# A change to a kernel

A Trainium2 kernel in raw Bass. Each change is traced through the code before it is run; then its result is given, and at the end why.

## The inputs

From the reference program:

~~~python
D_MODEL = 1024
BATCH = 1
SEQ = 512
DEPTH = 2
CTX_LEN = 256
GRID_W = 64
Q_BLOCK = 128
RET_CHUNK = 128
ROPE_BASE = 10000.0
NORM_EPS = 1e-6
N_MOD = 6
RET_HEADS = 4
RET_DK = 128
RET_DV = 256
RET_DECAY_START = 5.0
RET_BWD_OFFSET = 0.5
MLA_HEADS = 8
MLA_Q_RANK = 256
MLA_KV_RANK = 256
MLA_NOPE = 64
MLA_ROPE = 32
MLA_V = 128
GQA_HEADS = 8
GQA_KV_HEADS = 2
GQA_HD = 128
FFN_HIDDEN = ((8 * D_MODEL + 3 * 256 - 1) // (3 * 256)) * 256
RET_W = RET_HEADS * RET_DV
MLA_W = MLA_HEADS * MLA_V
GQA_W = GQA_HEADS * GQA_HD
N_BRANCH = 3
IN_SIZES = (
    RET_HEADS * RET_DK,
    RET_HEADS * RET_DK,
    RET_W,
    RET_W,
    MLA_Q_RANK,
    MLA_KV_RANK,
    MLA_ROPE,
    GQA_W,
    GQA_KV_HEADS * GQA_HD,
    GQA_KV_HEADS * GQA_HD,
    N_BRANCH * D_MODEL,
)
IN_DIM = sum(IN_SIZES)
kernel_name = 'hybrid_ret_mla_gqa_dit_trunk'
_drawn_inputs = setup_inputs
def setup_inputs(seed: int = 0) -> dict:
    key = jax.random.key(seed)
    ks = jax.random.split(key, 22)
    f32 = jnp.float32
    D = D_MODEL
    def normal(k, shape, s=1.0):
        return jax.random.normal(k, shape, f32) * s
    def dense(k, shape, fan_in, gain=1.0):
        return jax.random.normal(k, shape, f32) * (gain * fan_in ** -0.5)
    def norm_gain(k, shape):
        return 1.0 + 0.02 * jax.random.normal(k, shape, f32)
    return {
        'x': normal(ks[0], (BATCH, SEQ, D)),
        'c': normal(ks[1], (BATCH, D)),
        'ctx': normal(ks[2], (BATCH, CTX_LEN, D)),
        'c_ctx': normal(ks[3], (D,)),
        'w_mod': dense(ks[4], (DEPTH, D, N_MOD * D), D, 0.5),
        'b_mod': normal(ks[5], (DEPTH, N_MOD * D), 0.02),
        'g_mix': norm_gain(ks[6], (DEPTH, D)),
        'w_in': dense(ks[7], (DEPTH, D, IN_DIM), D),
        'g_mla_q': norm_gain(ks[8], (DEPTH, MLA_Q_RANK)),
        'g_mla_kv': norm_gain(ks[9], (DEPTH, MLA_KV_RANK)),
        'w_mla_qb': dense(ks[10], (DEPTH, MLA_Q_RANK, MLA_HEADS * (MLA_NOPE + MLA_ROPE)), MLA_Q_RANK),
        'w_mla_kvb': dense(ks[11], (DEPTH, MLA_KV_RANK, MLA_HEADS * (MLA_NOPE + MLA_V)), MLA_KV_RANK),
        'g_gqa_q': norm_gain(ks[12], (DEPTH, GQA_HD)),
        'g_gqa_k': norm_gain(ks[13], (DEPTH, GQA_HD)),
        'w_ret_o': dense(ks[14], (DEPTH, RET_W, D), RET_W),
        'w_mla_o': dense(ks[15], (DEPTH, MLA_W, D), MLA_W),
        'w_gqa_o': dense(ks[16], (DEPTH, GQA_W, D), GQA_W),
        'w_out': dense(ks[17], (DEPTH, D, D), D),
        'g_ffn': norm_gain(ks[18], (DEPTH, D)),
        'w_ffn_in': dense(ks[19], (DEPTH, D, 2 * FFN_HIDDEN), D),
        'w_ffn_out': dense(ks[20], (DEPTH, FFN_HIDDEN, D), FFN_HIDDEN),
        'g_final': norm_gain(ks[21], (D,)),
    }
def setup_inputs(seed=0):
    import zlib
    import numpy as np
    out = dict(_drawn_inputs(seed))
    spreads = {}
    factors = {'g_mix': 8.0,
     'g_mla_q': 8.0,
     'g_mla_kv': 8.0,
     'w_mla_qb': 2.944,
     'g_gqa_q': 8.0,
     'g_gqa_k': 8.0,
     'g_ffn': 6.684,
     'g_final': 2.743}
    for name, (base, spread) in spreads.items():
        noise = np.random.default_rng([zlib.crc32(name.encode()), seed]).standard_normal(out[name].shape)
        drawn = base * np.exp(spread * noise) if base else spread * noise
        out[name] = jnp.asarray(drawn.astype(out[name].dtype))
    for name, factor in factors.items():
        out[name] = (out[name] * factor).astype(out[name].dtype)
    return out
~~~

## The kernel

This version passes the check below. Parts that the changes do not touch are left out, as marked.

~~~python
from contextlib import ExitStack
import numpy as np
import concourse.bass as bass
from concourse import mybir
F32 = mybir.dt.float32
F32R = mybir.dt.float32r
ALU = mybir.AluOpType
ACT = mybir.ActivationFunctionType
AX = mybir.AxisListType
P = 128
D = 1024
LAT = 512
CTX = 256
TOK = LAT + CTX
DEPTH = 2
KT = D // P
# ... lines 17 to 19 left out
RET_HEADS, RET_DK, RET_DV = 4, 128, 256
MLA_HEADS, MLA_RANK, MLA_NOPE, MLA_ROPE, MLA_V = 8, 256, 64, 32, 128
MLA_QK = MLA_NOPE + MLA_ROPE
RKT = MLA_RANK // P
GQA_HEADS, GQA_KV, GQA_HD = 8, 2, 128
FFN = 2816
FT = FFN // P
# ... lines 27 to 35 stand in the diff
NCONST = 4
O_RQ = 0
O_RK = O_RQ + RET_HEADS * RET_DK
O_RV = O_RK + RET_HEADS * RET_DK
O_RG = O_RV + RET_HEADS * RET_DV
# ... lines 41 to 45 left out
O_GV = O_GK + GQA_KV * GQA_HD
O_GATE = O_GV + GQA_KV * GQA_HD
G_LAYER = 2 * KT + 2 * RKT + 2
G_FINAL = DEPTH * G_LAYER
NGAIN = G_FINAL + KT
DEC1 = LAT + 3 * P
DEC2 = LAT + P
DEC = DEC1 + DEC2
def add(a, b, times=1):
    out = dict(a)
    for name, n in b.items():
        out[name] = out.get(name, 0) + n * times
# ... lines 58 to 64 stand in the diff
LAG = {"s_rinv": 1, "s_pn": 1, "t_ready": 2, "t_hi": 2, "t_lo": 2, "y_ready": 2, "y_hi": 2, "y_lo": 2}
def attention(nq, first=0, last=0):
    out = {name: nq for name in ("s_ready", "s_max", "s_nm", "s_exp")}
    for name, lag in LAG.items():
        out[name] = (nq // 2 if name[0] == "y" else nq) + lag * (last - first)
# ... lines 70 to 75 left out
def plan():
    phases, now = [], {"f_lo": 2, "y_lo": 1, "m_add": 1}
    def phase(kind, layer, turns, per, once=(), **args):
        nonlocal now
        once = dict(once)
        phases.append(dict(kind=kind, layer=layer, turns=turns, per=per, base=dict(now), once=once, **args))
        now = add(add(now, once), per, turns)
    for layer in range(DEPTH):
        full = layer < DEPTH - 1
        nt = TOK if full else LAT
        nq = nt // P
        units = 8 if full else 6
# ... lines 88 to 92 left out
        phase("mods", layer, 0, {}, {"mod": 1 + layer}, gains=range(1 + layer))
        summed = {"sq_used": 1, "n_std": 1, "n_rstd": 1, "n_diag": 1, "n_bc": 1}
        if layer:
            phase("summed", layer, 0, {}, summed, nt=TOK)
        phase("norm", layer, 0, {}, norm, nt=TOK, first=True)
        phase("mla_in", layer, 0, {}, total(
            {"chunk": 6, "free0": 3, "free1": 2, "v_stat": 2, "v_std": 2, "v_rstd": 2,
# ... lines 100 to 126 stand in the diff
        phase("out", layer, KT // 2, total({"chunk": 2, "free0": 1, "free1": 1}, sums, *[VECTOR] * (2 * nmod)),
              nt=nt, kt=KT, mod=2, nmod=nmod, j0=5 * KT, home=0, sums=True)
        if layer == 0:
            phase("mods", layer, 0, {}, {"mod": 1}, gains=(1,))
        phase("summed", layer, 0, {}, summed, nt=nt)
        phase("norm", layer, 0, {}, norm, nt=nt, first=False)
        for g, (t0, n) in enumerate(GROUPS):
            phase("ffn", layer, n // 2, {"chunk": 4, "free0": 2, "free1": 2, "f_hi": 2, "f_lo": 2},
                  nt=nt, paired=g == 0)
            nmod = 2 - 2 * layer
# ... lines 137 to 148 left out
    def __init__(self, ph, i=0, end=False):
# ... lines 150 to 152 left out
    def v(self, name, k=0):
        per = self.per.get(name, 0)
        at = self.base.get(name, 0) + k
        return at + self.i * per if per else at
# ... lines 157 to 160 left out
class Tiles:
    def __init__(self, at, ka, nq, first):
        self.at, self.ka, self.nq, self.first = at, ka, nq, first
    def v(self, name, m):
        n = self.nq // 2 if name[0] == "y" else self.nq
        return self.at.v(name, self.ka * n + m + 1 + (0 if self.first else LAG.get(name, 0)))
    def steps(self, last):
# ... lines 168 to 170 left out
    def prob(self, m):
# ... lines 172 to 184 left out
def build(nc, a):
    ctx = ExitStack()
    with ctx:
# ... lines 188 to 190 left out
        def sem(name):
            if name not in sems:
                sems[name] = ctx.enter_context(nc.semaphore(name))
            return sems[name]
        at = (nc.sbuf_base + 31) // 32 * 32
# ... lines 196 to 198 left out
        at = (nc.sbuf_base + 31) // 32 * 32
        early = nc.alloc_sbuf_tensor_at("early", [P, EARLY, CH], F32, offset=at)
        hh, hl = sb("hh", [P, KT, TOK], F32R), sb("hl", [P, KT, TOK], F32R)
        at = (nc.sbuf_base + 31) // 32 * 32
        yh, yl = sb("yh", [P, KT, TOK], F32R), sb("yl", [P, KT, TOK], F32R)
        side = nc.alloc_sbuf_tensor_at("side", [P, KT, TOK], F32, offset=at)
        raw = sb("raw", [P, 2, CH])
        wh, wl = sb("wh", [P, 2, CH], F32R), sb("wl", [P, 2, CH], F32R)
        kh, kl = sb("kh", [P, TOK], F32R), sb("kl", [P, TOK], F32R)
        qh, ql = sb("qh", [P, TOK], F32R), sb("ql", [P, TOK], F32R)
        q2h, q2l = sb("q2h", [P, TOK], F32R), sb("q2l", [P, TOK], F32R)
        vh, vl = sb("vh", [P, 2, TOK], F32R), sb("vl", [P, 2, TOK], F32R)
        tmp = sb("tmp", [P, 3, TOK])
        prob = sb("prob", [P, 4, TOK])
        pth, ptl = sb("pth", [P, 6, 2 * P], F32R), sb("ptl", [P, 6, 2 * P], F32R)
        rope = sb("rope", [P, 2, LAT])
        at = (nc.sbuf_base + 31) // 32 * 32
        fence = sb("fence", [P, DEC + 8])
        dec = nc.alloc_sbuf_tensor_at("dec", [P, DEC], F32, offset=at)
# ... lines 218 to 235 left out
        ps = ctx.enter_context(nc.psum_tensor("ps", [P, 8 * LAT], F32))
        BANK = LAT
        def home(kind, i, k=0):
# ... lines 239 to 244 left out
        def pair(slot):
            return ps[:, 2 * BANK * slot:2 * BANK * slot + TOK]
# ... lines 247 to 252 left out
        FOLD = (6 * BANK, 7 * BANK)
        vh_f = vh[:, :, :].rearrange("p a b -> p (a b)")
# ... lines 255 to 262 stand in the diff
        @block.sync
        def _(sp):
# ... lines 265 to 277 left out
        def _(act):
            def split(at, k):
                s = at.slot(k)
                act.wait_ge(sem(f"raw_in{s}"), at.half(k) * 16)
                used = at.v("chunk", k - 1)
                if not isinstance(used, int) or used > 0:
                    act.wait_ge(sem("product"), used)
                act.activation(wh[:, s, :], raw[:, s, :], ACT.Copy).then_inc(sem("w_hi"), 1)
            def plain(at, kc, slot, dst, rows=P, nt=TOK):
                act.wait_ge(sem("product"), at.v("chunk", kc + 1))
                act.activation(dst[0:rows, 0:nt], pair(slot)[0:rows, 0:nt], ACT.Copy).then_inc(sem("e_hi"), 1)
            def std(at, k, nt, n, rows=P):
                act.wait_ge(sem("v_stat"), at.v("v_stat", k + 1))
                act.activation(tmp[0:rows, 2, 0:nt], pair(AUX)[0:rows, 0:nt], ACT.Sqrt, bias=eps[0:rows, :],
                               scale=1.0 / n).then_inc(sem("v_std"), 1)
            def roped(at, kc, kv, kf, slot, dst, rows, r0, nt, scale=1.0, before=lambda: None):
                act.wait_ge(sem("product"), at.v("chunk", kc + 1))
                act.wait_ge(sem("v_lo"), at.v("v_lo", kv))
                act.activation(tmp[0:rows, 0, 0:nt], pair(slot)[0:rows, 0:nt], ACT.Copy,
                               scale=scale).then_inc(sem(f"free{slot}"), 1)
                before()
                act.wait_ge(sem("v_full"), at.v("v_full", kf + 1))
                act.activation(dst[r0:rows, 0:nt], tmp[r0:rows, 0, 0:nt], ACT.Copy).then_inc(sem("v_hi"), 1)
# ... lines 301 to 305 left out
            def attend(at, ka, nt, scale, home, fill=lambda n: None, first=False, last=False):
                c = Tiles(at, ka, nt // P, first)
                for n in range(c.steps(last)):
                    if n < c.nq:
# ... lines 310 to 315 left out
                        act.activation(prob[:, c.prob(n), 0:w], ps[:, s0:s0 + w], ACT.Exp, bias=nm[:, n:n + 1],
                                       scale=scale(n), accum_out=rs[:, n:n + 1]).then_inc(sem("s_exp"), 1)
# ... lines 318 to 321 left out
                    if c.has(m):
                        st = c.span(m)
                        act.wait_ge(sem("t_ready"), c.v("t_ready", m))
                        act.activation(pth[:, 0:st, (m % 2) * P:(m % 2) * P + P],
                                       ps[:, TRANS:TRANS + st * P].rearrange("p (s q) -> p s q", q=P),
                                       ACT.Copy).then_inc(sem("t_hi"), 1)
            def y_hi(c, b, home):
                col = 2 * P * (b % (c.nq // 2))
# ... lines 330 to 348 stand in the diff
                q, pieces, k, v = mla_steps(nt // P, raws)
                ck = c0 + 1 + raws
                def fill(n):
                    if query and n == q:
                        split(at, c0 + 1)
                        act.wait_ge(sem("product"), at.v("chunk", c0 + 1))
                        act.wait_ge(sem("v_lo"), at.v("v_lo", kp))
                        act.activation(tmp[:, 0, 0:nt], pair(0)[:, 0:nt], ACT.Copy).then_inc(sem("free0"), 1)
                    for j, steps in enumerate(pieces):
# ... lines 358 to 364 stand in the diff
                    if query and n == k:
                        act.wait_ge(sem("k_ready"), at.v("k_ready", kp + 1))
                        act.activation(keys[par][0][0:MLA_NOPE, :], pair(0)[0:MLA_NOPE, :], ACT.Copy).then_inc(
# ... lines 368 to 373 left out
            def gqa_query(at, c0, f0, kq, kg, par, nt, layer, raws=GQA_RAWS, query=True):
                col = layer * G_LAYER + 2 * KT + 2 * RKT
                qs, pieces = gqa_steps(nt // P, raws)
                def fill(n):
# ... lines 378 to 383 left out
                        act.wait_ge(sem("product"), at.v("chunk", c0 + 1))
                        act.wait_ge(sem("v_lo"), at.v("v_lo", kq))
                        act.activation(tmp[:, 0, 0:nt], pair(0)[:, 0:nt], ACT.Copy, scale=gains[:, col:col + 1])
                        act.activation(tmp[:, 2, 0:nt], pair(0)[:, 0:nt], ACT.Square).then_inc(sem("free0"), 1)
                    if query and n == 2:
                        act.wait_ge(sem("v_stat"), at.v("v_stat", kq + 1))
                        act.activation(qsc[:, par, 0:nt // P], ps[:, QSUM:QSUM + nt // P], ACT.Sqrt,
                                       bias=eps[:, :], scale=1.0 / GQA_HD).then_inc(sem("v_std"), 1)
                    if query and n == 3:
                        act.wait_ge(sem("v_full"), at.v("v_full", kq + 1))
                        act.activation(queries[par][0][:, 0:nt], tmp[:, 0, 0:nt], ACT.Copy).then_inc(
# ... lines 395 to 401 stand in the diff
                    sem("m_in"), 16)
            def mod_row(at, km):
                act.wait_ge(sem("m_prod"), at.v("m_prod", km + 1))
                act.activation(tmp[:, 2, (km % 2) * P:(km % 2 + 1) * P], ps[:, ROW:ROW + P],
                               ACT.Copy).then_inc(sem("m_row"), 1)
            def root(at, n, dst, src):
                if at.v("chunk") < NCHUNK:
# ... lines 409 to 429 left out
            for ph in PHASES:
# ... lines 431 to 466 left out
                            act.wait_ge(sem("product"), at.v("chunk", 2 * j + k + 1))
                            if j:
                                act.wait_ge(sem("v_lo"), at.v("v_lo", 2))
# ... lines 470 to 478 left out
                                           ACT.Copy).then_inc(sem("v_hi"), 1)
# ... lines 480 to 483 left out
                        sem("v_hi"), 1)
                elif kind in ("mla_first", "gqa_first"):
                    head, scale = heads(ph)
# ... lines 487 to 491 left out
                elif kind in ("mla", "gqa"):
                    head, scale = heads(ph)
# ... lines 494 to 500 left out
                elif kind in ("mla_last", "gqa_last"):
                    head, scale = heads(ph)
                    attend(at, 0, nt, scale(1), home(kind, MLA_HEADS // 2 - 1, 1),
                           head(at, 0, 0, 0, 0, 0, query=False), last=True)
                elif kind == "gqa_in":
                    act.wait_ge(sem("free1"), at.v("free1"))
                    act.dma_start(rope[:, :, :], a["rope"][0]).then_inc(sem("tab_in"), 16)
                    for j in range(GQA_KV):
                        split(at, 2 * j + 1)
                        act.wait_ge(sem("product"), at.v("chunk", 2 * j + 1))
                        act.wait_ge(sem("v_lo"), at.v("v_lo", j))
                        act.activation(tmp[:, 0, :], pair(0)[:, :], ACT.Copy)
                        act.activation(tmp[:, 1, :], pair(0)[:, :], ACT.Square).then_inc(sem("free0"), 1)
                        split(at, 2 * j + 2)
                        act.wait_ge(sem("product"), at.v("chunk", 2 * j + 2))
                        act.activation(prob[:, 0, :], pair(1)[:, :], ACT.Copy).then_inc(sem("free1"), 1)
                        std(at, j, TOK, GQA_HD)
                        act.wait_ge(sem("vt"), at.v("vt", j + 1))
                        act.activation(vh[:, j, :], pair(1)[:, :], ACT.Copy).then_inc(sem("vt_hi"), 1)
                        act.wait_ge(sem("v_full"), at.v("v_full", j + 1))
# ... lines 521 to 527 stand in the diff
                            if ph["nmod"]:
                                mod_load(2 * i + (ph["j0"] + k))
                            split(t, k + 1)
                            act.wait_ge(sem("g_in"), t.v("g_in", k + 1) * 16)
# ... lines 532 to 538 stand in the diff
                    act.wait_ge(sem("v_lo"), at.v("v_lo"))
                    load_gate(at, 0, ph["g0"])
                    with act.Fori(0, turns - 1) as i:
                        turn(i)
# ... lines 543 to 548 stand in the diff
                        act.dma_start(dec[:, :], a["dec"][bass.ds(i, 1)].rearrange("a p n -> (a p) n")).then_inc(
# ... lines 550 to 576 stand in the diff
                            act.wait_ge(sem("rs_sd"), t.v("rs_sd", u + 1))
                            if u >= 3:
                                act.wait_ge(sem("rs_used"), t.v("rs_used", u - 2))
                            act.activation(pth_f[:, (u % 3) * LAT:(u % 3) * LAT + w], prob[:, u % 3, 0:w],
                                           ACT.Copy).then_inc(sem("rs_hi"), 1)
                        act.wait_ge(sem("rs_used"), t.v("rs_used", units))
                        for e in range(2):
# ... lines 584 to 590 stand in the diff
                        for e in range(2):
                            act.wait_ge(sem("v_full"), t.v("v_full", 3 + e))
                            act.activation(yh[:, bass.ds(2 * i + e, 1), 0:nt], prob[:, e, 0:nt],
                                           ACT.Copy).then_inc(sem("v_hi"), 1)
# ... lines 595 to 598 left out
                    act.wait_ge(sem("mg_add"), at.v("mg_add"))
# ... lines 600 to 633 left out
                            act.wait_ge(sem("product"), t.v("chunk", 2 * k + 1))
                            act.wait_ge(sem("free1"), t.v("free1", k - 1))
                            act.activation(tmp[:, k, 0:nt], pair(0)[:, 0:nt], ACT.Silu).then_inc(sem("free0"), 1)
                            split(t, 2 * k + 2)
                            act.wait_ge(sem("free1"), t.v("free1", k + 1))
# ... lines 639 to 650 left out
        def _(dve):
            def split(at, k):
                s = at.slot(k)
                dve.wait_ge(sem("w_hi"), at.v("chunk", k + 1))
                dve.tensor_tensor(wl[:, s, :], raw[:, s, :], wh[:, s, :].bitcast(F32), ALU.subtract).then_inc(
                    sem("w_lo"), 1)
# ... lines 657 to 664 left out
            def roped(at, kv, kp, slot, kfree, hi, lo, r0, nt):
                dve.wait_ge(sem(f"free{slot}"), at.v(f"free{slot}", kfree))
                cosine(at, r0)
                sine(at, kp, r0)
                dve.wait_ge(sem("v_full"), at.v("v_full", kv[1] + 1))
                dve.wait_ge(sem("v_hi"), at.v("v_hi", kv[0] + 1))
                dve.tensor_tensor(lo[r0:P, 0:nt], tmp[r0:P, 0, 0:nt], hi[r0:P, 0:nt].bitcast(F32),
                                  ALU.subtract).then_inc(sem("v_lo"), 1)
# ... lines 673 to 718 left out
                                  ALU.add).then_inc(sem("v_full"), 1)
            def query_lo(at, kv, par, nt):
                dve.wait_ge(sem("v_full"), at.v("v_full", kv + 1))
                dve.wait_ge(sem("v_hi"), at.v("v_hi", kv + 1))
                dve.tensor_tensor(queries[par][1][:, 0:nt], tmp[:, 0, 0:nt],
                                  queries[par][0][:, 0:nt].bitcast(F32), ALU.subtract).then_inc(
                    sem("v_lo"), 1)
# ... lines 726 to 731 left out
                        dve.wait_ge(sem("free0"), at.v("free0", f0 + 1))
# ... lines 733 to 756 left out
                        dve.wait_ge(sem("free0"), at.v("free0", f0 + 1))
# ... lines 758 to 778 left out
                                  ALU.add).then_inc(sem("m_add"), 1)
# ... lines 780 to 786 left out
            for ph in PHASES:
# ... lines 788 to 794 left out
                                      ALU.add).then_inc(sem("m_add"), 1)
                elif kind == "mods":
                    dve.wait_ge(sem("m_add"), at.v("m_add"))
# ... lines 798 to 841 left out
                elif kind == "mla_in":
                    for j, nt_j in enumerate((TOK if layer < DEPTH - 1 else LAT, TOK)):
# ... lines 844 to 847 left out
                        for k in range(RKT):
                            col = g0 + 2 * KT + j * RKT + k
# ... lines 850 to 854 left out
                            dve.wait_ge(sem("v_hi"), at.v("v_hi", 2 * j + k + 1))
                            dve.tensor_tensor(ranks[:, j, 1, k, 0:nt_j], tmp[:, k, 0:nt_j],
                                              ranks[:, j, 0, k, 0:nt_j].bitcast(F32), ALU.subtract).then_inc(
                                sem("v_lo"), 1)
# ... lines 859 to 864 left out
                    dve.wait_ge(sem("v_hi"), at.v("v_hi", 6))
                    dve.tensor_tensor(k2l[rows, :], tmp[rows, 0, :], k2h[rows, :].bitcast(F32),
                                      ALU.subtract).then_inc(sem("v_lo"), 1)
                elif kind in ("mla_first", "gqa_first"):
                    head, scale = heads(ph)
# ... lines 870 to 874 left out
                elif kind in ("mla", "gqa"):
                    head, scale = heads(ph)
# ... lines 877 to 883 left out
                elif kind in ("mla_last", "gqa_last"):
                    head, scale = heads(ph)
                    attend(at, 0, nt, scale(1), home(kind, MLA_HEADS // 2 - 1, 1),
                           head(at, 0, 0, 0, 0, 0, query=False), last=True)
                elif kind == "gqa_in":
                    tabs += 1
                    dve.wait_ge(sem("tab_in"), 16 * tabs)
                    for j in range(GQA_KV):
# ... lines 892 to 894 left out
                        col = g0 + 2 * KT + 2 * RKT + 1
# ... lines 896 to 903 left out
                elif kind == "merge":
                    with dve.Fori(0, turns) as i:
                        t = At(ph, i)
                        for k in range(2):
                            split(t, k + 1)
                            dve.wait_ge(sem("g_sig"), t.v("g_sig", k + 1))
                            dve.wait_ge(sem("product"), t.v("chunk", k + 1))
                            z = xz[:, bass.ds(2 * i + k, 1), 0:nt]
                            dve.tensor_tensor(z if ph["first"] else prob[:, k:k + 1, 0:nt],
                                              pair(k)[:, 0:nt].unsqueeze(1), tmp[:, k:k + 1, 0:nt],
                                              ALU.mult).then_inc(sem(f"free{k}"), 1)
                            if not ph["first"]:
                                dve.wait_ge(sem(f"free{k}"), t.v(f"free{k}", 1))
                                dve.tensor_tensor(z, z, prob[:, k:k + 1, 0:nt], ALU.add).then_inc(sem("mg_add"), 1)
                                dve.wait_ge(sem("mg_add"), t.v("mg_add", k + 1))
                            if ph["nmod"]:
                                mod_add(t, k, 0, 2 * i + (ph["j0"] + k))
                elif kind == "ret":
# ... lines 922 to 937 stand in the diff
                            w = LAT if u < 6 else CTX
                            d0 = (3 * P - P * u if u < 4 else DEC1 + P - P * (u - 4) if u < 6
                                  else 3 * P - P * (u - 6))
                            dve.wait_ge(sem("rs_ready"), t.v("rs_ready", u + 1))
                            if u >= 3:
                                dve.wait_ge(sem("rs_lo"), t.v("rs_lo", u - 2))
# ... lines 944 to 950 stand in the diff
                                              ALU.mult).then_inc(sem(f"free{e}"), 1)
                        dve.wait_ge(sem("v_std"), t.v("v_std", 1))
# ... lines 953 to 959 stand in the diff
                            dve.wait_ge(sem("v_full"), t.v("v_full", 3 + e))
                            dve.wait_ge(sem("v_hi"), t.v("v_hi", 3 + e))
                            dve.tensor_tensor(yl[:, bass.ds(2 * i + e, 1), 0:nt], prob[:, e:e + 1, 0:nt],
                                              yh[:, bass.ds(2 * i + e, 1), 0:nt].bitcast(F32),
                                              ALU.subtract).then_inc(sem("v_lo"), 1)
# ... lines 965 to 974 left out
                    dve.wait_ge(sem("m_add"), at.v("m_add"))
# ... lines 976 to 986 left out
                            dve.wait_ge(sem("product"), t.v("chunk", k + 1))
# ... lines 988 to 1011 left out
                            dve.wait_ge(sem("free0"), t.v("free0", k + 1))
                            dve.wait_ge(sem("product"), t.v("chunk", 2 * k + 2))
                            dve.wait_ge(sem("f_lo"), t.v("f_lo", k - 1))
                            dve.tensor_tensor(prob[:, k, 0:nt], pair(1)[:, 0:nt], tmp[:, k, 0:nt],
                                              ALU.mult).then_inc(sem("free1"), 1)
# ... lines 1017 to 1042 left out
            pool.memset(mark[:, 3:4], 0.0).then_inc(sem("m_add"), 1)
# ... lines 1044 to 1047 left out
                    pool.wait_ge(sem("product"), at.v("chunk"))
# ... lines 1049 to 1085 left out
        def _(pe):
# ... lines 1087 to 1091 left out
            def project(at, kc, slot, kfree, mov, kts, nt, cut, rows=P, kt0=0, ktn=None, done=True, piece=False, late={}):
                s = at.slot(kc)
                if kfree is not None and (at.base.get(f"free{slot}", 0) + kfree > 0 or not isinstance(at.i, int)):
                    pe.wait_ge(sem(f"free{slot}"), at.v(f"free{slot}", kfree))
                pe.wait_ge(sem("w_lo"), at.v("chunk", kc + 1))
                for kt in range(kts):
                    g = kt0 + kt
                    if g in late:
                        pe.wait_ge(sem(late[g][0]), late[g][1])
                    outs = [(pair(slot)[0:rows, r0:r1], (r0, r1)) for r0, r1 in ranges(nt)]
                    ins = three(outs, [w[:, s, cut(kt if piece else g)] for w in (wh, wl)],
                                [lambda c, x=x: x(g, c) for x in mov], g == 0, g == (ktn or kts) - 1)
                if done:
                    ins.then_inc(sem("product"), 1)
                return ins
# ... lines 1107 to 1119 left out
                            ins.then_inc(sem("product"), 1)
# ... lines 1121 to 1184 left out
                pe.wait_ge(sem("m_add"), at.v("m_add", km - 1))
                pe.matmul(ps[:, FOLD[km % 2]:FOLD[km % 2] + 2], tmp[:, 2, (km % 2) * P:(km % 2 + 1) * P],
                          sel[:, :], start=True, stop=True).then_inc(sem("m_fold"), 1)
            def gate(at, kc, f, steps, n, nt):
                if n in steps:
                    j, w = steps.index(n), KT // len(steps)
                    project(at, kc, 0, None if j else f, H, w, nt, whole, kt0=j * w, ktn=KT,
                            done=j == len(steps) - 1)
            def mla_head(at, c0, f0, kp, nt, raws=MLA_RAWS, query=True):
                q, pieces, k, v = mla_steps(nt // P, raws)
                ck, fk = c0 + 1 + raws, f0 + 1 + raws
                s = at.slot(ck)
                def fill(n):
# ... lines 1198 to 1204 stand in the diff
                        for kt in range(RKT):
                            ins = three([(pair(0)[0:MLA_NOPE, r0:r1], (r0, r1)) for r0, r1 in ranges(TOK)],
# ... lines 1207 to 1209 left out
                    if query and n == v:
                        pe.wait_ge(sem("free0"), at.v("free0", fk + 1))
# ... lines 1212 to 1217 left out
                        ins.then_inc(sem("product"), 1)
# ... lines 1219 to 1225 left out
                        pe.wait_ge(sem("free0"), at.v("free0", f0 + 1))
# ... lines 1227 to 1240 left out
            for ph in PHASES:
# ... lines 1242 to 1287 left out
                    pe.wait_ge(sem("v_lo"), at.v("v_lo"))
# ... lines 1289 to 1291 left out
                    pe.wait_ge(sem("v_lo"), at.v("v_lo", 1))
# ... lines 1293 to 1300 left out
                            pe.wait_ge(sem("v_lo"), t.v("v_lo", k))
# ... lines 1302 to 1304 left out
                    pe.wait_ge(sem("v_lo"), at.v("v_lo"))
                    attend(at, 0, 1, nt, heads(ph)(at, 0, 0, 0, query=False), last=True)
                elif kind == "gqa_in":
                    pe.wait_ge(sem("m_add"), at.v("m_add"))
# ... lines 1309 to 1313 left out
                        pe.wait_ge(sem("free0"), at.v("free0", j + 1))
                        stats(at, tmp, (1,), TOK, j)
                        pe.wait_ge(sem("free1"), at.v("free1", j + 1))
# ... lines 1317 to 1320 left out
                elif kind == "merge":
                    with pe.Fori(0, turns) as i:
                        t = At(ph, i)
                        for k in range(2):
                            if k == 0:
                                pe.wait_ge(sem("v_lo"), at.v("v_lo"))
                                pe.wait_ge(sem("y_lo"), at.v("y_lo"))
                            for r in range(2):
                                project(t, k, k, None if r else 0, Y, KT // 2, nt, whole, kt0=r * KT // 2, ktn=KT,
                                        done=r == 1)
                                if ph["nmod"]:
# ... lines 1332 to 1356 stand in the diff
                            if u >= 3:
                                pe.wait_ge(sem("rs_sd"), t.v("rs_sd", u - 2))
                            tile = u if u < 6 else u - 2
                            r0, r1 = span(u)
                            three([(ps[:, (4 + u % 3) * BANK:(4 + u % 3) * BANK + r1 - r0], (r0, r1))],
                                  [x[:, tile * P:(tile + 1) * P] for x in (kh, kl)],
                                  [lambda c, x=x: x[:, c[0]:c[1]] for x in (qh, ql)], True, True).then_inc(
                                sem("rs_ready"), 1)
# ... lines 1365 to 1378 left out
                        pe.wait_ge(sem("y_sq"), t.v("y_sq", 2))
# ... lines 1380 to 1441 left out
def stream_of(w):
    out = np.zeros((NCHUNK, P, CH), np.float32)
    n = 0
    def put(m, at=0, step=P):
        nonlocal n
        kt, cols = m.shape[0] // P, m.shape[1]
        out[n].reshape(P, CH // step, step)[:, :kt, at:at + cols] = m.reshape(kt, P, cols).transpose(1, 0, 2)
        n += 1
# ... lines 1450 to 1456 left out
    for layer in range(DEPTH):
        win = w["w_in"][layer]
        col = lambda o, k=0, c=P: win[:, o + k * P:o + k * P + c]
        for o in (O_CQ, O_CKV):
            for k in range(RKT):
                put(col(o, k))
# ... lines 1463 to 1495 stand in the diff
                put(col(O_RG, 2 * h + e))
        merge("w_ret_o")
        for m in range(KT):
            put(w["w_out"][layer][:, m * P:(m + 1) * P])
# ... lines 1500 to 1536 left out
~~~

## The check

Each version is built for the chip and then run in the instruction-level simulator with its race detector on. The run must end, and the outputs must be finite and agree with the reference within bounds. A version can fail by a data race, a semaphore race, a deadlock, NaN or inf, wrong values, a read of memory that it has not written, or a refusal by the build. The simulator fills memory that was never written with NaN and refuses most reads of bytes that still belong to an earlier tile.

## Change 1, to the kernel above

~~~diff
--- before.py
+++ after.py
@@ -27,9 +27,8 @@
 GROUPS = [(0, 8), (8, 8), (16, 6)]
 N_MOD = 6
 EARLY = 2 * KT
-NGATE = 3 * KT
-GATE_ORDER = (1, 2, 0)
-MLA_RAWS, GQA_RAWS = 2, 1
+NRAW = 4 * KT
+MLA_RAWS, GQA_RAWS = 2, 2
 CH = KT * P
 STRIP = 32
 NSTRIP = P // STRIP
@@ -58,7 +57,7 @@
     return out
 PLAIN = {"e_hi": 1}
 VECTOR = {"m_in": 1, "m_prod": 1, "m_row": 1, "m_fold": 1, "m_add": 1}
-GATED = {"chunk": 1, "free0": 1, "g_out": 1}
+SPILLED = {"chunk": 1, "free0": 1, "g_out": 1}
 VALUES = {"vt": 1, "vt_hi": 1, "vt_lo": 1}
 ROPED = {"v_c": 1, "v_s": 2, "v_full": 1, "v_hi": 1, "v_lo": 1}
 NORMED = {"v_stat": 1, "v_std": 1, "v_rstd": 1, "v_norm": 1}
@@ -100,27 +99,27 @@
              "v_norm": 4, "v_hi": 5, "v_lo": 5, "tab": 1}, ROPED))
         head = total({"chunk": 2, "free0": 3, "k_ready": 1}, PLAIN, PLAIN, ROPED)
         att = attention(nq)
-        raws = [GATED] * MLA_RAWS
+        raws = [SPILLED] * MLA_RAWS
         phase("mla_first", layer, 0, {}, total(head, head, *raws, attention(nq, first=1)), nt=nt)
         phase("mla", layer, MLA_HEADS // 2 - 1, total(head, head, att, att, *raws, *raws), nt=nt)
         phase("mla_last", layer, 0, {}, total(*raws, attention(nq, last=1)), nt=nt)
         nmod = 1 - layer
         merge = total({"chunk": 2, "free0": 1, "free1": 1, "mg_add": 2, "g_in": 2, "g_sig": 2}, *[VECTOR] * (2 * nmod))
         phase("merge", layer, KT // 2, add(merge, {"mg_add": -2}), nt=nt, first=True, nmod=nmod, j0=2 * KT,
-              g0=NGATE * layer)
+              g0=NRAW * layer, gs=2)
         phase("gqa_in", layer, 0, {}, total(
             {"tab": 1}, *[total({"chunk": 2, "free0": 1, "free1": 1}, VALUES, ROPED, NORMED)] * GQA_KV))
         query = total({"chunk": 1, "free0": 1}, NORMED, ROPED)
-        raws = [GATED] * GQA_RAWS
+        raws = [SPILLED] * GQA_RAWS
         phase("gqa_first", layer, 0, {}, total(query, query, *raws, attention(nq, first=1)), nt=nt)
         phase("gqa", layer, GQA_HEADS // 2 - 1, total(query, query, att, att, *raws, *raws), nt=nt)
         phase("gqa_last", layer, 0, {}, total(*raws, attention(nq, last=1)), nt=nt)
-        phase("merge", layer, KT // 2, merge, nt=nt, first=False, nmod=nmod, j0=3 * KT, g0=NGATE * layer + KT)
+        phase("merge", layer, KT // 2, merge, nt=nt, first=False, nmod=nmod, j0=3 * KT, g0=NRAW * layer + 2 * KT, gs=1)
         phase("ret", layer, RET_HEADS, total(
-            {"chunk": 6, "free0": 4, "free1": 4, "dec": 1, "rs_ready": units, "rs_sd": units,
+            {"chunk": 4, "free0": 3, "free1": 3, "dec": 1, "g_in": 2, "rs_ready": units, "rs_sd": units,
              "rs_hi": units, "rs_lo": units, "rs_used": units, "v_stat": 1, "v_std": 1, "v_rstd": 1,
-             "y_sq": 2, "v_full": 2, "v_hi": 2, "v_lo": 2}, ROPED, ROPED, VALUES), nt=nt)
-        phase("merge", layer, KT // 2, merge, nt=nt, first=False, nmod=nmod, j0=4 * KT, g0=NGATE * layer + 2 * KT)
+             "y_sq": 2, "v_full": 2, "v_hi": 2, "v_lo": 2}, ROPED, ROPED, VALUES), nt=nt, g0=NRAW * layer + 1)
+        phase("merge", layer, KT // 2, merge, nt=nt, first=False, nmod=nmod, j0=4 * KT, g0=NRAW * layer + 3 * KT, gs=1)
         phase("z", layer, 0, {}, {"z_hi": KT, "z_lo": KT}, nt=nt)
         phase("zero", layer, 0, {}, {"o_acc": 2})
         sums = {"o_sq": 2, "o_acc": 2}
@@ -255,8 +254,8 @@
         vl_f = vl[:, :, :].rearrange("p a b -> p (a b)")
         pth_f = pth[:, :, :].rearrange("p a b -> p (a b)")
         ptl_f = ptl[:, :, :].rearrange("p a b -> p (a b)")
-        gspill = nc.dram_tensor("gspill", (DEPTH * NGATE, P, TOK), F32, kind="Internal").ap()
-        def gate_row(j):
+        gspill = nc.dram_tensor("gspill", (DEPTH * NRAW, P, TOK), F32, kind="Internal").ap()
+        def spilled(j):
             return gspill[bass.ds(j, 1)].rearrange("a p n -> (a p) n")
         xspill = nc.dram_tensor("xspill", (D, TOK), F32, kind="Internal").ap()
         block = ctx.enter_context(nc.Block())
@@ -330,19 +329,19 @@
                 act.wait_ge(sem("y_ready"), c.v("y_ready", b))
                 act.activation(yh[:, bass.ds(home(b), 1), col:col + 2 * P], ps[:, OUTS:OUTS + 2 * P],
                                ACT.Copy).then_inc(sem("y_hi"), 1)
-            def gate_out(at, kc, f, kg, nt):
+            def spill(at, kc, f, kg, nt, full):
                 act.wait_ge(sem("product"), at.v("chunk", kc + 1))
                 out = at.v("g_out", kg)
                 if not isinstance(out, int) or out > 0:
                     act.wait_ge(sem("g_out"), out * 16)
-                if nt > LAT:
-                    stage, row = prob[:, 3, 0:nt], gate_row(out)
-                    act.activation(stage, pair(0)[:, 0:nt], ACT.Copy).then_inc(sem("free0"), 1)
+                if full:
+                    stage, row, value = prob[:, 3, 0:nt], spilled(out), pair(0)[:, 0:nt]
                 else:
-                    stage = side[:, 0:2, LAT:TOK]
-                    row = gate_row(out)[:, 0:LAT].rearrange("p (a n) -> p a n", a=2)
-                    act.activation(stage, pair(0)[:, 0:nt].rearrange("p (a n) -> p a n", a=2), ACT.Copy).then_inc(
-                        sem("free0"), 1)
+                    a = nt // (TOK - LAT)
+                    stage = side[:, 0:a, LAT:TOK]
+                    row = spilled(out)[:, 0:nt].rearrange("p (a n) -> p a n", a=a)
+                    value = pair(0)[:, 0:nt].rearrange("p (a n) -> p a n", a=a)
+                act.activation(stage, value, ACT.Copy).then_inc(sem("free0"), 1)
                 act.wait_ge(sem("free0"), at.v("free0", f + 1))
                 act.dma_start(row, stage).then_inc(sem("g_out"), 16)
             def mla_head(at, c0, f0, kp, kg, par, nt, raws=MLA_RAWS, query=True):
@@ -358,7 +357,7 @@
                         if n == steps[0]:
                             split(at, c0 + query + j + 1)
                         if n == steps[-1]:
-                            gate_out(at, c0 + query + j, f0 + query + j, kg + j, nt)
+                            spill(at, c0 + query + j, f0 + query + j, kg + j, (nt, TOK)[j], nt > LAT)
                     if query and n == q + 2:
                         act.wait_ge(sem("v_full"), at.v("v_full", kp + 1))
                         act.activation(queries[par][0][:, 0:nt], tmp[:, 0, 0:nt], ACT.Copy).then_inc(sem("v_hi"), 1)
@@ -395,7 +394,7 @@
                             sem("v_hi"), 1)
                     for j, steps in enumerate(pieces):
                         if n == steps[-1]:
-                            gate_out(at, c0 + query + j, f0 + query + j, kg + j, nt)
+                            spill(at, c0 + query + j, f0 + query + j, kg + j, nt, nt > LAT)
                 return fill
             def mod_load(j):
                 act.dma_start(mraw[:, :], a["wmod"][bass.ds(j, 1)].rearrange("a p n -> (a p) n")).then_inc(
@@ -521,7 +520,7 @@
                         act.activation(keys[j][0][:, :], tmp[:, 0, :], ACT.Copy).then_inc(sem("v_hi"), 1)
                 elif kind == "merge":
                     def load_gate(t, k, j):
-                        act.dma_start(tmp[:, k, 0:nt], gate_row(j)[:, 0:nt]).then_inc(sem("g_in"), 16)
+                        act.dma_start(tmp[:, k, 0:nt], spilled(j)[:, 0:nt]).then_inc(sem("g_in"), 16)
                     def turn(i, last=False):
                         t = At(ph, i)
                         for k in range(2):
@@ -532,7 +531,7 @@
                             act.activation(tmp[:, k, 0:nt], tmp[:, k, 0:nt], ACT.Sigmoid).then_inc(sem("g_sig"), 1)
                             if not (last and k):
                                 act.wait_ge(sem(f"free{1 - k}"), t.v(f"free{1 - k}", k))
-                                load_gate(t, 1 - k, 2 * i + (ph["g0"] + k + 1))
+                                load_gate(t, 1 - k, 2 * ph["gs"] * i + (ph["g0"] + ph["gs"] * (k + 1)))
                             if ph["nmod"]:
                                 mod_row(t, k)
                     act.wait_ge(sem("g_out"), at.v("g_out") * 16)
@@ -543,6 +542,7 @@
                     turn(turns - 1, last=True)
                 elif kind == "ret":
                     act.wait_ge(sem("free1"), at.v("free1"))
+                    act.wait_ge(sem("mg_add"), at.v("mg_add"))
                     split(at, 1)
                     def turn(i, last=False):
                         t = At(ph, i)
@@ -550,27 +550,23 @@
                             sem("dec_in"), 16)
                         act.wait_ge(sem("v_lo"), t.v("v_lo"))
                         for e in range(2):
-                            if e:
-                                split(t, 2)
-                            act.wait_ge(sem("product"), t.v("chunk", e + 1))
-                            act.activation(prob[:, e, :], pair(e)[:, :], ACT.Copy).then_inc(sem(f"free{e}"), 1)
-                        split(t, 3)
-                        act.wait_ge(sem("product"), t.v("chunk", 3))
+                            act.dma_start(prob[:, e, :], spilled(4 * i + (ph["g0"] + 2 * e))).then_inc(sem("g_in"), 16)
+                        act.wait_ge(sem("product"), t.v("chunk", 1))
                         act.activation(tmp[:, 0, 0:nt], pair(0)[:, 0:nt], ACT.Copy).then_inc(sem("free0"), 1)
+                        split(t, 2)
                         act.wait_ge(sem("vt"), t.v("vt", 1))
                         act.activation(vh_f[:, :], ps[:, 5 * BANK:8 * BANK], ACT.Copy).then_inc(sem("vt_hi"), 1)
-                        split(t, 4)
                         act.wait_ge(sem("v_full"), t.v("v_full", 1))
                         act.activation(qh[:, 0:nt], tmp[:, 0, 0:nt], ACT.Copy).then_inc(sem("v_hi"), 1)
-                        roped(t, 3, 1, 1, 1, kh, P, 0, TOK, scale=RET_DK ** -0.5, before=lambda: split(t, 5))
+                        roped(t, 1, 1, 1, 1, kh, P, 0, TOK, scale=RET_DK ** -0.5, before=lambda: split(t, 3))
                         for e in range(2):
-                            act.wait_ge(sem("product"), t.v("chunk", 5 + e))
+                            act.wait_ge(sem("product"), t.v("chunk", 3 + e))
                             if e == 0:
                                 act.wait_ge(sem("v_lo"), t.v("v_lo", 2))
                             act.activation(tmp[:, 1 + e, 0:nt], pair(e)[:, 0:nt], ACT.Silu).then_inc(
                                 sem(f"free{e}"), 1)
                             if e == 0:
-                                split(t, 6)
+                                split(t, 4)
                         units = 8 if nt > LAT else 6
                         for u in range(units):
                             w = LAT if u < 6 else CTX
@@ -584,7 +580,7 @@
                             act.activation((tmp[:, 0, 0:nt], prob[:, 2, 0:nt])[e], pair(e)[:, 0:nt],
                                            ACT.Square).then_inc(sem("y_sq"), 1)
                         if not last:
-                            split(t, 7)
+                            split(t, 5)
                         act.wait_ge(sem("v_stat"), t.v("v_stat", 1))
                         act.activation(prob[:, 2, 0:nt], pair(AUX)[:, 0:nt], ACT.Sqrt, bias=eps[:, :],
                                        scale=1.0 / RET_DV).then_inc(sem("v_std"), 1)
@@ -922,16 +918,14 @@
                     split(at, 1)
                     def turn(i, last=False):
                         t = At(ph, i)
-                        for k in range(2, 4):
-                            split(t, k)
+                        split(t, 2)
                         dve.wait_ge(sem("vt_hi"), t.v("vt_hi", 1))
                         dve.tensor_tensor(vl_f[:, :], ps[:, 5 * BANK:8 * BANK], vh_f[:, :].bitcast(F32),
                                           ALU.subtract).then_inc(sem("vt_lo"), 1)
+                        roped(t, (0, 0), 0, 0, 1, qh, ql, 0, nt)
+                        split(t, 3)
+                        roped(t, (1, 1), 1, 1, 1, kh, kl, 0, TOK)
                         split(t, 4)
-                        roped(t, (0, 0), 0, 0, 2, qh, ql, 0, nt)
-                        split(t, 5)
-                        roped(t, (1, 1), 1, 1, 2, kh, kl, 0, TOK)
-                        split(t, 6)
                         units = 8 if nt > LAT else 6
                         dve.wait_ge(sem("dec_in"), t.v("dec", 1) * 16)
                         for u in range(units):
@@ -944,7 +938,7 @@
                             dve.tensor_tensor(prob[:, u % 3, 0:w], ps[:, (4 + u % 3) * BANK:(4 + u % 3) * BANK + w],
                                               dec[:, d0:d0 + w], ALU.mult).then_inc(sem("rs_sd"), 1)
                         if not last:
-                            split(t, 7)
+                            split(t, 5)
                         for e in range(2):
                             dve.wait_ge(sem("y_sq"), t.v("y_sq", e + 1))
                             dve.tensor_tensor(prob[:, e, 0:nt], pair(e)[:, 0:nt], tmp[:, 1 + e, 0:nt],
@@ -953,7 +947,7 @@
                         dve.reciprocal(prob[:, 2, 0:nt], prob[:, 2, 0:nt]).then_inc(sem("v_rstd"), 1)
                         dve.wait_ge(sem("v_rstd"), t.v("v_rstd", 1))
                         for e in range(2):
-                            dve.wait_ge(sem(f"free{e}"), t.v(f"free{e}", 4))
+                            dve.wait_ge(sem(f"free{e}"), t.v(f"free{e}", 3))
                             dve.tensor_tensor(prob[:, e, 0:nt], prob[:, e, 0:nt], prob[:, 2, 0:nt],
                                               ALU.mult).then_inc(sem("v_full"), 1)
                         for e in range(2):
@@ -1198,7 +1192,7 @@
                     if query and n == q:
                         project(at, c0, 0, f0, R[0], RKT, nt, whole)
                     for j, steps in enumerate(pieces):
-                        gate(at, c0 + query + j, f0 + query + j, steps, n, nt)
+                        gate(at, c0 + query + j, f0 + query + j, steps, n, (nt, TOK)[j])
                     if query and n == k:
                         pe.wait_ge(sem("free0"), at.v("free0", fk))
                         pe.wait_ge(sem("w_lo"), at.v("chunk", ck + 1))
@@ -1332,25 +1326,24 @@
                                     (mod_fold if r else mod_row)(t, k)
                 elif kind == "ret":
                     units = 8 if nt > LAT else 6
+                    pe.wait_ge(sem("m_add"), at.v("m_add"))
                     with pe.Fori(0, turns) as i:
                         t = At(ph, i)
-                        for e in range(2):
-                            project(t, e, e, 0, H, KT, TOK, whole)
-                        project(t, 2, 0, 1, H, KT, nt, whole)
+                        project(t, 0, 0, 0, H, KT, nt, whole)
                         pe.wait_ge(sem("v_std"), t.v("v_std"))
                         pe.wait_ge(sem("v_lo"), t.v("v_lo"))
-                        pe.wait_ge(sem("free1"), t.v("free1", 1))
+                        pe.wait_ge(sem("g_in"), t.v("g_in", 2) * 16)
                         for tt in range(TOK // P):
                             for e in range(2):
                                 c0 = 5 * BANK + (2 * tt + e) * P
                                 ins = pe.transpose(ps[:, c0:c0 + P], prob[:, e, tt * P:(tt + 1) * P], ident[:, :])
                         ins.then_inc(sem("vt"), 1)
-                        project(t, 3, 1, 1, H, KT, TOK, whole)
-                        project(t, 4, 0, 2, H, KT, nt, whole)
-                        project(t, 5, 1, 2, H, KT, nt, whole)
+                        project(t, 1, 1, 0, H, KT, TOK, whole)
+                        for e in range(2):
+                            project(t, 2 + e, e, 1, H, KT, nt, whole)
                         pe.wait_ge(sem("v_lo"), t.v("v_lo", 2))
                         for e in range(2):
-                            pe.wait_ge(sem(f"free{e}"), t.v(f"free{e}", 3))
+                            pe.wait_ge(sem(f"free{e}"), t.v(f"free{e}", 2))
                         def span(u):
                             return (0, LAT) if u < 6 else (LAT, TOK)
                         def score(u):
@@ -1463,33 +1456,35 @@
         kr = split_rope(np.pad(col(O_KR, 0, MLA_ROPE), ((0, 0), (MLA_NOPE, 0))), MLA_NOPE)
         for k in range(2):
             put(kr[k * D // 2:(k + 1) * D // 2])
-        def gate(j):
-            put(col(O_GATE + GATE_ORDER[j // KT] * D, j % KT))
+        def gate(branch, m):
+            put(col(O_GATE + branch * D, m))
+        def latent_raws(j):
+            gate(1, j)
+            put(col(O_RV, j))
+        def grouped_raws(j):
+            for r in (2 * j, 2 * j + 1):
+                gate((2, 0)[r // KT], r % KT)
         def merge(name):
             for m in range(KT):
                 put(w[name][layer][:, m * P:(m + 1) * P])
         for h in range(MLA_HEADS):
             step = MLA_NOPE + MLA_V
             put(split_rope(w["w_mla_qb"][layer][:, h * MLA_QK:(h + 1) * MLA_QK], MLA_NOPE))
-            for j in range(MLA_RAWS if h else 0):
-                gate(MLA_RAWS * (h - 1) + j)
+            if h:
+                latent_raws(h - 1)
             put(w["w_mla_kvb"][layer][:, h * step:(h + 1) * step], step=256)
-        for j in range(MLA_RAWS):
-            gate(MLA_RAWS * (MLA_HEADS - 1) + j)
+        latent_raws(MLA_HEADS - 1)
         merge("w_mla_o")
         for kv in range(GQA_KV):
             put(split_rope(col(O_GK, kv), 0))
             put(col(O_GV, kv))
         for h in range(GQA_HEADS):
             put(split_rope(col(O_GQ, h % GQA_KV * (GQA_HEADS // GQA_KV) + h // GQA_KV), 0))
-            for j in range(GQA_RAWS if h else 0):
-                gate(MLA_RAWS * MLA_HEADS + GQA_RAWS * (h - 1) + j)
-        for j in range(GQA_RAWS):
-            gate(MLA_RAWS * MLA_HEADS + GQA_RAWS * (GQA_HEADS - 1) + j)
+            if h:
+                grouped_raws(h - 1)
+        grouped_raws(GQA_HEADS - 1)
         merge("w_gqa_o")
         for h in range(RET_HEADS):
-            for e in range(2):
-                put(col(O_RV, 2 * h + e))
             put(split_rope(col(O_RQ, h), 0))
             put(split_rope(col(O_RK, h), 0))
             for e in range(2):
~~~

### Trace

1. The hunks in order.
- Constants: `NGATE` and `GATE_ORDER` go, `NRAW = 4 * KT` = 32, `GQA_RAWS` 1 to 2.
- `GATED` is renamed `SPILLED`.
- Plan: merges get `g0`, `gs`. `ret` goes from 6 chunks to 4 and from 4 to 3 on `free0` and `free1`, and gains `g_in` 2.
- `gspill`: 32 rows per layer; `gate_row` becomes `spilled`.
- `spill`: staging in `prob[:, 3]` or `side[:, 0:a, LAT:TOK]`, from PSUM `pair(0)`.
- Act fills: MLA raw widths `(nt, TOK)[j]`; GQA width `nt`.
- Act merge: gate row stride `gs`.
- Act `ret`: new wait on `mg_add`, DMA of two rows into `prob[:, e, :]`, renumbered splits.
- DVE `ret`: splits and `free` counts renumbered.
- PE `gate`: widths `(nt, TOK)[j]`.
- PE `ret`: wait on `m_add`, value projections removed, wait on `g_in`.
- `stream_of`: value weights move into MLA, gates regrouped.

2. Row numbers. MLA has `SPILLED` twice per head: first 2, three turns of 4, last 2, giving 16. GQA now gives the same 16, so 32 = `NRAW`, and layer 1 starts at `g_out` = 32. `latent_raws(j)` puts gate 1 at row 2j and value column block j at row 2j+1. Ret reads `4 * i + (g0 + 2 * e)` with `g0` = 1: head 0 rows 1 and 3, head 1 rows 5 and 7, head 3 rows 13 and 15. These are blocks 2h+e, so they match.

3. Merge rows. First merge: row 0, then `4*i + 2*(k+1)`: i=0 gives 2 and 4, i=1 gives 6 and 8; the last turn loads only 14. All are even rows, hence gate 1. GQA raws r = 0..7 hold gate 2 at rows 16..23, and r = 8..15 hold gate 0 at 24..31. The bases `2 * KT` = 16 and `3 * KT` = 24 agree with the branch each merge closes.

4. Weight stream. Per layer the old order had 24 gates and 8 value blocks; the new has 16 MLA raws and 16 GQA raws. The total stays 32. Ret now puts q, k and two `O_RG`, which is 4 and equals `"chunk": 4`. GQA puts query h and then `grouped_raws(h - 1)`, with the final pair after the loop, matching `query, query, *raws` in the first phase and `*raws` in the last. Turn counts are even (GQA 2+4 = 6, ret 4), so the two weight slots keep parity.

5. Width in layer 1, where nt = 512. Is the value row complete for 768 tokens? PE uses `(nt, TOK)[j]`, j=1 giving 768 columns of `pair(0)` in banks 0 and 1, as the `pair(0)[0:MLA_NOPE, :]` key use does. `spill` gets nt = 768 with `full` false, since `nt > LAT` is judged in the caller. Then a = 768 // 256 = 3, the stage is `side[:, 0:3, 512:768]`, and the row is `[:, 0:768]` viewed as 3 by 256. Ret therefore reads only written bytes. Gate rows hold 512 and merge reads `[:, 0:nt]`.

6. Does the third staged strip hit live data? `side` is at the offset of `yh`, so the strip is `yh[:, 2, 512:768]`. Layer 1 writes `yh` up to nt = 512 and `merge` projects nt columns. Reuse of the stage waits `g_out` at `out * 16`. The printed lines show no other reader of that strip in this span.

7. The new DMA into `prob[:, e, :]`. Who last touched it? First turn: the previous merge writes `prob[:, k]` and reads it in the DVE add that increments `mg_add`; `act.wait_ge(sem("mg_add"), at.v("mg_add"))` covers both. In layer 1 columns 512:768 are not touched by merge; the last users are attention's PE transposes, and Act waits `t_ready` for every tile before leaving attention. Later turns: the last readers of columns 0:nt are the Act copy into `yh` (`v_hi`) and the DVE subtraction (`v_lo`), which waits `v_hi`; in layer 1 columns 512:768 were last read by the transposes, for which Act waited at `vt`. Act waits `t.v("v_lo")` before the DMA. Closed.

8. DRAM order. The Trainium skill says DMAs are ordered only by completion semaphores. Act waited `g_out` at its phase base times 16 in the GQA merge, after all 32 spills of the layer, before the ret loads. The row writes have landed.

9. `g_in`. Two loads are in flight on one semaphore, and the skill warns that intermediate values prove nothing. PE waits `t.v("g_in", 2) * 16`, the full sum of both, so no partial total is trusted. Each merge adds 1 + 3×2 + 1 = 8, equal to 4 turns of 2. The next turn's loads come after Act's `v_lo` wait, which lies behind PE's `g_in` wait, so no increments mix.

10. Overwriting `prob[:, 0]` by the DVE decay product: DVE waits `rs_ready` 1, incremented by a PE score matmul behind the transposes. The TensorE page says matmuls complete in program order, so the transposes have read it.

11. Transposes write banks 5 to 7. Mod folding used banks 6 and 7, with DVE reading them before `m_add`; `pe.wait_ge(sem("m_add"), at.v("m_add"))` orders that. The statistics bank is covered by the `v_std` wait, and later turns by `v_lo`. The removed `free1` wait protected the Act copies into `prob`, now replaced by `g_in`.

12. Ret counts in turn 0. `free0`: q copy 1, Silu 2, output product 3. `free1`: k copy 1, Silu 2, product 3. PE uses 0 for q and for k, 1 for the gates, 2 before outputs; DVE waits 3 at the end. DVE `roped` uses `kfree` 1 for slots 0 and 1, both met by the tmp copies. A middle turn adds 3 and the last is alike.

13. Is there a wait cycle? Chunk 0 is split on entry and `split(at, 1)` handles chunk 1. Act: product 1, copy q, `split(t, 2)`, `vt`. PE reaches `vt` with q and `g_in` only. DVE `split(t, 2)` needs Act's split, already issued, then `vt_hi`, then roped q. Act roped k needs product 2, whose weights were split earlier, and `v_lo` 1; then it runs split 3 before awaiting `v_full` 2. DVE does split 3 and then roped k. PE chunk 2 needs split 2 and chunk 3 needs split 3. Split 4 prepares the next turn's chunk 0, split 5 its chunk 1. The last turn omits 5, and the next phase does `split(at, 1)`. No cycle. The new `mg_add` wait before the first split needs only the merge chunks, already split.

14. GQA with two raws. `gqa_steps(nt // P, raws)` and the head-to-head offsets are left out. The visible calls use `c0 + query + j`, `f0 + query + j` and `kg + j`, which are right for two raws. The stage `prob[:, 3]` is reused only after `g_out`. Whether the step lists suit nq = 4 and 6 cannot be read off; the printed part shows no fault.

15. Weighing. No fault is found in rows, widths, counts or order. The riskiest new access is the DMA into `prob[:, e, :]`, closed by the `mg_add` and `v_lo` waits before it and PE's full `g_in` wait after it. The residue is the unseen GQA step list and any other use of the third `side` strip. The forecast is a pass.

Verdict before the run: it passes the check (chance of passing: 82 in 100).

### Result

The version passed the check. It also gave the right result on a Trainium2 chip.

## Why change 1 passed

A near version failed with a data race:

~~~text
PsumBankConflict: PSUM bank conflict (core 0): PE WRITE(ps) and the earlier DVE READ(ps) both use PSUM bank 7, partitions 0-31, and nothing orders them: the earlier instruction is DVE instruction #737 and engine PE is only synchronized with DVE instructions through #736.
Prior Instruction I-5256 : DVE TensorTensor out=[dt.float32@mods_set:R[DVE_tmp_5267][[192, 128], [1, 2]]] in=[dt.float32@ps_set+3584:[[4096, 128], [1, 2]], dt.float32@bmod_set:R[DVE_tmp_5261][[96, 128], [1, 1], [0, 2]]] op=AluOpType.add  update:S[m_add]++1
[cut]
~~~

From that version to this one:

~~~diff
--- before.py
+++ after.py
@@ -1327,4 +1327,5 @@
                 elif kind == "ret":
                     units = 8 if nt > LAT else 6
+                    pe.wait_ge(sem("m_add"), at.v("m_add"))
                     with pe.Fori(0, turns) as i:
                         t = At(ph, i)
~~~

The place most easily broken is PSUM banks 5 to 7 at the start of `ret`. The value transposes write `ps` from `5 * BANK`, 12 blocks of 128 columns, so exactly banks 5, 6 and 7. The preceding `merge` in layer 0 folds its modulation sums at `FOLD = (6 * BANK, 7 * BANK)`. DVE reads them in an add that increments `m_add`.

The near version lacks only `pe.wait_ge(sem("m_add"), at.v("m_add"))`. Its message names a PE write and a DVE read at `ps_set+3584`, which is 7 × 512, bank 7, with PE ordered only through DVE #736. The unordered read #737 updates `m_add`. It is likely the last fold of the GQA merge (k = 1) against the transposes, though the message does not print the PE instruction.

The old kernel projected chunks 0, 1 and 2 before transposing. Chunk 1 needs the `w_lo` of DVE's `split(at, 1)`, which stands after the merge's last `mod_add`. Now only chunk 0 precedes the transposes, and the merge's `split(t, 2)` prepares it before that `mod_add`. The added Act wait on `mg_add`, passed on through `g_in`, also stops short: DVE issues that add before `mod_add`.

The rule, from the PSUM page and the message, is that two engines on one bank and quadrant must be ordered.

The trace in hindsight. The forecast was right. Step 11 decided it: it named banks 6 and 7, the DVE reads and the `m_add` wait. It did not say that the removed projections had carried this order through `w_lo`, and step 15 ranked the DMA into `prob[:, e, :]` as riskier. Recounted: 16 + 16 rows, ret rows 1 to 15 odd, 8 gate loads per merge, 4 chunks and 3 frees per ret turn.

Step 14 rested on the left-out `gqa_steps`, and step 6 on there being no unseen use of `side`. The passing run settles both for the simulator, and the chip's result was also right.

To carry over. When work is removed between one phase's DVE read of a PSUM bank and the next phase's PE write to it, check whether the removed matmuls' `w_lo` waits were what ordered the two, and whether any remaining wait reaches past that last read.
